# Transformer block: sparse attention, gated recurrence, gated merge, and squared-ReLU MLP

A Trainium2 kernel in raw Bass, and a series of changes to it. Each change is traced through the code, then its result is given.

SP streams weight units into the four slots of `w_raw`; ACT makes the high part `w_hi`, Pool the low part `w_lo`, and PE forms each product from three matmuls per chunk into a PSUM bank. Outside the gated merge, ACT or DVE then empties the bank and counts it on `lin_evac`, while PE counts finished products on `group_done`. The block runs modulation and a first norm, the projections, the gated recurrence over `BH` heads, attention over `AH` heads, a gated merge of both branches, an output projection with a second norm, and an MLP in two halves. Long stretches are hardware loops whose semaphore targets grow with the loop index. All ordering between engines comes from explicit semaphore waits.

## The inputs

The reference program's inputs, by name, type and shape:

~~~text
x: float32 [1, 512, 1024]
c: float32 [1, 1024]
w_ada: float32 [1, 1024, 6144]
b_ada: float32 [1, 6144]
norm1_g: float32 [1, 1024]
w_in: float32 [1, 1024, 5444]
q_lat_norm_g: float32 [1, 256]
w_uq: float32 [1, 256, 512]
w_uq_idx: float32 [1, 256, 256]
q_norm_g: float32 [1, 64]
k_norm_g: float32 [1, 64]
k_idx_norm_g: float32 [1, 64]
hgrn_lb: float32 [2, 512]
hgrn_o_norm_g: float32 [1, 512]
w_proj_a: float32 [1, 512, 1024]
w_proj_b: float32 [1, 512, 1024]
w_out: float32 [1, 1024, 1024]
norm2_g: float32 [1, 1024]
w_mlp1: float32 [1, 1024, 4096]
b_mlp1: float32 [1, 4096]
w_mlp2: float32 [1, 4096, 1024]
b_mlp2: float32 [1, 1024]
~~~

## The kernel

This version passes the check below. Parts that the changes do not touch are left out, as marked.

~~~python
from contextlib import ExitStack
import concourse.bass as bass
from concourse import mybir
F32 = mybir.dt.float32
F32R = mybir.dt.float32r
I8 = mybir.dt.int8
ALU = mybir.AluOpType
ACT = mybir.ActivationFunctionType
P = 128
WS = 4
EPS = 1e-6
MASKED = -3.0e38
TAKEN = -3.4028235e38
TAKEN_BELOW = -3.3e38
FORBID = -1.0e30
def hybrid_block(nc, x, c, w_ada, b_ada, norm1_g, w_in, q_lat_norm_g, w_uq, w_uq_idx, q_norm_g,
                 k_norm_g, k_idx_norm_g, hgrn_lb, hgrn_o_norm_g, w_proj_a, w_proj_b, w_out,
                 norm2_g, w_mlp1, b_mlp1, w_mlp2, b_mlp2, out):
    T, D = x.shape[1], x.shape[2]
    KC = D // P
    TB = T // P
    R = q_lat_norm_g.shape[1]
    AW = w_proj_a.shape[1]
    HD = q_norm_g.shape[1]
    AH = AW // HD
    IH = w_uq_idx.shape[2] // HD
    BW = w_proj_b.shape[1]
    BH = BW // P
    DFF = w_mlp1.shape[2]
    TOPK = min(256, T // 4)
    RC, AC, MH = R // P, AW // P, DFF // P // 2
    assert (KC, TB, RC, AC, BH, IH, TOPK) == (8, 4, 2, 4, 4, 4, P) and 2 * HD == P and MH == 16
    C_QLAT = 0
    C_K = C_QLAT + R
    C_V = C_K + AW
    C_KIDX = C_V + AW
    C_WIDX = C_KIDX + HD
    C_B = C_WIDX + IH
    C_GA = C_B + 4 * BW
    C_GB = C_GA + D
# ... lines 41 to 43 left out
    V_BADA = V_B2 + KC
    V_LB = V_BADA + 6 * KC
    V_OG = V_LB + 2 * BH
    V_HQ = V_OG + BH
    V_HK = V_HQ + 1
    assert V_HK == P - 1
    U_KIDX, U_WIDX, U_K, U_UQI, U_V, U_UQ, U_B = 2, 3, 4, 8, 9, 13, 14
    U_M = U_B + 16
    U_O = U_M + 3 * KC
    U_1 = [U_O + KC, U_O + KC + 2 * MH]
    U_2 = [u + MH for u in U_1]
    N_UNITS = U_2[1] + MH
# ... lines 56 to 59 left out
    G = [0]
    for g in groups:
        G.append(G[-1] + g)
    E_O = G[U_M]
    E_1 = [E_O + KC, E_O + 2 * KC + MH]
    E_2 = [e + MH for e in E_1]
    w_in_v = w_in[0].rearrange("(k p) n -> p k n", p=P)
    w_uq_v = w_uq[0].rearrange("(k p) (m n) -> p k m n", p=P, n=P)
    w_uqi_v = w_uq_idx[0].rearrange("(k p) (m n) -> p k m n", p=P, n=P)
    w_pa_v = w_proj_a[0].rearrange("(k p) n -> p k n", p=P)
    w_pb_v = w_proj_b[0].rearrange("(k p) n -> p k n", p=P)
    w_out_v = w_out[0].rearrange("(k p) n -> p k n", p=P)
    w_1_v = w_mlp1[0].rearrange("(k p) n -> p k n", p=P)
# ... lines 73 to 75 left out
    with ExitStack() as ctx:
        base = -(-nc.sbuf_base // 32) * 32
        KB = 1024
        at = {}
        def place(name, offset, shape, dt=F32):
            at[name] = nc.alloc_sbuf_tensor_at(name, shape, dt, offset=base + offset)
            return at[name]
# ... lines 83 to 88 left out
        RB = 96 * KB
# ... lines 90 to 96 left out
        RA = 128 * KB
# ... lines 98 to 110 left out
        RL = 168 * KB
# ... lines 112 to 138 left out
        RC_ = 200 * KB
# ... lines 140 to 153 left out
        EPSC = sc[:, 33:34]
        LBD = sc[:, 34:38]
        A2 = sc[:, 40:48]
        SHIFT1, SCALE1, GATE1, SHIFT2, SCALE2, GATE2 = (mod[:, 8 * i:8 * i + 8] for i in range(6))
        bank = [ctx.enter_context(nc.psum_tensor(f"bank{i}", [P, T], F32)) for i in range(8)]
        def sem(name):
            return ctx.enter_context(nc.semaphore(name))
# ... lines 161 to 185 left out
            sem("ob_ready"))
        logit_done, logit_masked, nmax_ready, exp_done, prob_ready = (
            sem("logit_done"), sem("logit_masked"), sem("nmax_ready"), sem("exp_done"),
            sem("prob_ready"))
        prob_turned, probT_ready, pv_done, oahi_ready, oa_ready = (
            sem("prob_turned"), sem("probT_ready"), sem("pv_done"), sem("oahi_ready"), sem("oa_ready"))
        gates_ready, merged_ready = sem("gates_ready"), sem("merged_ready")
        u_hi_ready, u_ready = sem("u_hi_ready"), sem("u_ready")
        y_turned, out_staged = sem("y_turned"), sem("out_staged")
        out_written = [sem("out_written0"), sem("out_written1")]
        block = ctx.enter_context(nc.Block())
        ds = bass.ds
        OFF_Q = [P * b * (b + 1) // 2 for b in range(TB)]
        OFF_K = [0, 512, 896, 1152]
        @block.sync
        def _(sp):
            for k in range(TB):
                sp.dma_start(x_nat[:, k], x[0, k * P:(k + 1) * P, :]).then_inc(x_loaded, 16)
            for k in range(KC):
                if k >= 4:
                    sp.wait_ge(ada_used, k - 3)
                sp.dma_start(ada_raw[:, k % 4], w_ada_v[0, k]).then_inc(ada_loaded[k % 4], 16)
            def load(n, slot, halves):
                if not isinstance(n, int) or n >= WS:
                    sp.wait_ge(lo_ready, n - WS + 1)
                for dst, src in halves:
                    sp.dma_start(dst, src).then_inc(w_loaded[slot], 16)
            def columns(view, slot, start, k0=0):
                return [(w_raw[:, slot, j:j + 4], view[:, k0 + j:k0 + j + 4, start]) for j in (0, 4)]
            load(0, 0, columns(w_in_v, 0, ds(C_QLAT, P)))
# ... lines 216 to 238 left out
                    s = (U_M + 3 * m + 2) % WS
                    at_m = (4 * i + m) * P
                    sp.compute_val(at_m * 4)
                    load(12 * i + (U_M + 3 * m + 2), s,
                         [(w_raw[:, s, 0:4], w_pa_v[:, :, ds(at_m, P)]),
                          (w_raw[:, s, 4:8], w_pb_v[:, :, ds(at_m, P)])])
            with sp.Fori(0, 2) as i:
                for j in range(4):
                    s = (U_O + j) % WS
                    load(4 * i + (U_O + j), s, columns(w_out_v, s, ds(((4 * i + j) * P), P)))
            for half in range(2):
                with sp.Fori(0, 4) as i:
                    for j in range(4):
                        s = (U_1[half] + j) % WS
                        load(4 * i + (U_1[half] + j), s,
                             columns(w_1_v, s, ds(((4 * i + (MH * half + j)) * P), P)))
                with sp.Fori(0, 4) as i:
                    for j in range(4):
                        s = (U_2[half] + j) % WS
                        load(4 * i + (U_2[half] + j), s,
                             columns(w_2_v, s, ds(((2 * i + j // 2) * P), P), MH * half + 8 * (j % 2)))
            for m in range(KC):
                sp.wait_ge(out_staged, m + 1)
                sp.dma_start(out_v[m], o_stage[:, m % 2]).then_inc(out_written[m % 2], 16)
            for b in range(2):
                sp.wait_ge(out_written[b], 16 * KC // 2)
        @block.gpsimd
        def _(pool):
            steps = [0]
            def step(ins):
                steps[0] += 1
                ins.then_inc(consts_step, 1)
                pool.wait_ge(consts_step, steps[0])
            step(nc.gpsimd.memset(ident[:], 0.0))
            step(nc.gpsimd.affine_select(out=ident[:], in_=ident[:], compare_op=ALU.not_equal, fill=1.0,
                                         base=0, pattern=[[-1, P]], channel_multiplier=1))
            step(nc.gpsimd.memset(ones[:], 1.0))
            step(nc.gpsimd.memset(EPSC, EPS))
            step(nc.gpsimd.memset(twins[:], 0.0))
            step(nc.gpsimd.memset(twins[0:HD, 0:HD], 1.0))
            step(nc.gpsimd.memset(twins[HD:P, HD:P], 1.0))
            step(nc.gpsimd.memset(causal[:], 0.0))
            step(nc.gpsimd.affine_select(out=causal[:], in_=causal[:], compare_op=ALU.is_ge, fill=MASKED,
                                         base=0, pattern=[[-1, P]], channel_multiplier=1))
            step(nc.gpsimd.memset(lvl_mask[:], 0.0))
            for l in range(7):
                H = 1 << l
# ... lines 286 to 288 left out
                for cm, b0, st in ((1, 0, -2 * H), (-1, H - 1, 2 * H)):
# ... lines 290 to 292 left out
                    if l < 6 or cm > 0:
                        step(last)
            last.then_inc(consts_ready, 1)
            def split_lo(n, s):
                pool.wait_ge(hi_ready, n + 1)
                nc.gpsimd.tensor_tensor(w_lo[:, s], w_raw[:, s], w_hi[:, s].bitcast(F32),
                                        ALU.subtract).then_inc(lo_ready, 1)
            with pool.Fori(0, N_UNITS // WS) as i:
                for s in range(WS):
# ... lines 302 to 305 left out
        def _(act):
            own = [0]
            def step(ins):
                own[0] += 1
                ins.then_inc(act_own, 1)
                act.wait_ge(act_own, own[0])
# ... lines 312 to 320 left out
            for r0, src in rows:
                act.dma_start(vec[r0:r0 + src.shape[0], :], src).then_inc(vec_loaded, 16)
            for r0, src in ((V_HQ, q_norm_g), (V_HK, k_norm_g)):
                for j in (0, HD):
                    act.dma_start(vec[r0:r0 + 1, j:j + HD], src).then_inc(vec_loaded, 16)
            for j in (0, HD):
                act.dma_start(sc[j:j + HD, 32:33], k_idx_norm_g.rearrange("a (n o) -> (a n) o", o=1),
                              allow_slow_non_contiguous=True).then_inc(vec_loaded, 16)
            def split_hi(n, s=None):
                if s is None:
                    s = n % WS
                    act.wait_ge(w_loaded[s], 32 * (n // WS + 1))
                nc.scalar.activation(w_hi[:, s], w_raw[:, s], ACT.Copy).then_inc(hi_ready, 1)
            def take(g, dst, b=None):
                act.wait_ge(group_done, g + 1)
                nc.scalar.activation(dst, bank[g % 2][:dst.shape[0]], ACT.Copy).then_inc(lin_evac, 1)
# ... lines 337 to 340 left out
            def square(src, buf=sq):
                s = nsq[0]
                nsq[0] += 1
                if s >= 2:
                    act.wait_ge(sq_summed, s - 1)
                nc.scalar.activation(buf[:, s % 2], src, ACT.Square).then_inc(sq_ready, 1)
# ... lines 347 to 350 left out
            def root(j, s_last, dst, width):
                act.wait_ge(sq_summed, s_last + 1)
                nc.scalar.activation(dst, bank[6 + j % 2][:], ACT.Sqrt, scale=1.0 / width,
                                     bias=EPSC).then_inc(rt_ready, 1)
# ... lines 355 to 396 left out
            def relus(qb):
                n = (qb + 1) * P
                for h in range(IH):
                    s = nrel[0]
                    nrel[0] += 1
                    act.wait_ge(score_done, s + 1)
                    if s >= 2:
                        act.wait_ge(rel_used, s - 1)
                    nc.scalar.activation(rel[:, s % 2, 0:n], bank[2 + h][:, 0:n], ACT.Relu,
                                         scale=HD ** -0.5 * IH ** -0.5).then_inc(rel_ready, 1)
# ... lines 407 to 420 left out
            def b_blocks(part):
                with act.Fori(0, 2) as i:
                    for j in range(4):
                        g = G[U_B] + 8 * part + j
                        act.wait_ge(group_done, 4 * i + (g + 1))
                        nc.scalar.activation(bT[:, ds(4 * i + (8 * part + j), 1)].rearrange("p o t -> p (o t)"),
                                             bank[g % 2][:], ACT.Copy).then_inc(lin_evac, 1)
                        n = U_B + 8 * part + j + WS
                        act.wait_ge(w_loaded[n % WS], 32 * i + 32 * (n // WS + 1))
                        split_hi(None, n % WS)
# ... lines 431 to 436 left out
            b_blocks(1)
            act.wait_ge(lin_evac, G[U_M])
            for sb in range(TB):
                act.wait_ge(i_turned, sb + 1)
                nc.scalar.activation(i_nat[:, sb], bank[2 + sb][:], ACT.Copy).then_inc(i_ready, 1)
            act.wait_ge(rt_used, 1 + 2 * AC)
            for h in range(BH):
                if h >= 1:
                    act.wait_ge(obhi_ready, h)
                    act.wait_ge(ob_ready, h)
                nc.scalar.activation(hg_t[:], bT[:, h], ACT.Sigmoid).then_inc(hg_sig, 1)
                nc.scalar.activation(bT[:, BH + h], bT[:, BH + h], ACT.Sigmoid).then_inc(hg_sig, 1)
                act.wait_ge(hg_gated, 2 * h + 1)
                nc.scalar.activation(hg_t[:], bT[:, 3 * BH + h], ACT.Sigmoid).then_inc(hg_sig, 1)
                act.wait_ge(ks_turned, h + 1)
                nc.scalar.activation(hg_kn[:], bank[6][:], ACT.Copy).then_inc(kn_ready, 1)
# ... lines 453 to 455 left out
                nc.scalar.activation(hg_qk[:, 1], bank[7][:], ACT.Sqrt, scale=1.0 / P,
                                     bias=EPSC).then_inc(ort_ready, 1)
                act.wait_ge(o_ready, h + 1)
                nc.scalar.activation(ob_hi[:, h], hg_t[:], ACT.Copy).then_inc(obhi_ready, 1)
# ... lines 460 to 475 left out
                        nc.scalar.activation(prT[:, OFF_K[kb]:OFF_K[kb] + w], bank[2 + kb][:, kb * P:T],
                                             ACT.Copy).then_inc(probT_ready, 1)
                    if (h - 1) % 2 == 1:
                        j = (h - 1) // 2
                        act.wait_ge(pv_done, h)
                        nc.scalar.activation(oa_hi[:, j], bank[j % 2][:], ACT.Copy).then_inc(oahi_ready, 1)
            act.wait_ge(ob_ready, BH)
            with act.Fori(0, 2) as i:
                for m in range(4):
                    for j in range(2):
                        src = w_ada_v[ds(i + 1, 1), 2 * m + j].rearrange("o p n -> p (o n)")
                        act.wait_ge(ada_used, 8 * i + (8 + 2 * m + j - 1))
                        act.dma_start(ada_raw[:, 2 + j], src).then_inc(ada_loaded[2 + j], 16)
                    for j in range(3):
                        n = U_M + 3 * m + j
                        act.wait_ge(group_done, 16 * i + G[n + 1])
                        if j < 2:
                            if j == 0:
                                act.wait_ge(merged_ready, 4 * i + max(m - 1, 0))
                            dst = (sig_a, sig_b)[j]
                            nc.scalar.activation(dst[:, m % 2], bank[4 * (m % 2) + j][:],
                                                 ACT.Sigmoid).then_inc(gates_ready, 1)
                        n4 = n + WS
                        act.wait_ge(w_loaded[n4 % WS], 96 * i + 32 * (n4 // WS + 1))
                        split_hi(None, n4 % WS)
            for m in range(KC):
                act.wait_ge(lin_evac, E_O + m + 1)
                square(xT[:, m], sq_o)
                split_hi(U_O + m + WS)
            root(11, 26, rt_o[:], D)
            for k in range(KC):
                act.wait_ge(t_ready, KC + RC + k + 1)
                nc.scalar.activation(h_hi[:, k], tmp[:, k % 2], ACT.Identity,
                                     bias=SHIFT2[:, k:k + 1]).then_inc(t_hi, 1)
            for half in range(2):
                with act.Fori(0, 4) as i:
                    for j in range(4):
                        n = U_1[half] + j
                        act.wait_ge(group_done, 4 * i + G[n + 1])
                        act.wait_ge(u_ready, 4 * i + max(MH * half + j - 1, 0))
                        nc.scalar.activation(relu_u[:, j % 2], bank[G[n] % 2][:], ACT.Relu,
                                             bias=col[:, ds(4 * i + (V_B1 + MH * half + j), 1)]
                                             ).then_inc(lin_evac, 1)
                        act.wait_ge(lin_evac, 4 * i + (E_1[half] + j + 1))
                        nc.scalar.activation(u_hi[:, ds(4 * i + j, 1)].rearrange("p o t -> p (o t)"),
                                             relu_u[:, j % 2], ACT.Square).then_inc(u_hi_ready, 1)
                        act.wait_ge(w_loaded[n % WS], 32 * i + 32 * (n // WS + 2))
                        split_hi(None, n % WS)
# ... lines 524 to 536 left out
        def _(dve):
            own = [0]
            def step(ins):
                own[0] += 1
                ins.then_inc(dve_own, 1)
                dve.wait_ge(dve_own, own[0])
            v = nc.vector
            dve.wait_ge(consts_ready, 1)
            dve.wait_ge(col_ready, 1)
            step(v.tensor_tensor(CA, CS, col[:, V_C:V_C + KC], ALU.mult))
            dve.wait_ge(vec_loaded, 16 * 15)
            step(v.tensor_tensor(LBD, col[:, V_LB:V_LB + BH], col[:, V_LB + BH:V_LB + 2 * BH], ALU.max))
            v.tensor_tensor(LBC, col[:, V_LB:V_LB + BH], LBD, ALU.subtract)
            v.tensor_tensor(OML, col[:, V_LB + BH:V_LB + 2 * BH], LBD, ALU.subtract).then_inc(lb_ready, 1)
            def ada_sum(acc, k, slot, loaded):
                dve.wait_ge(ada_loaded[slot], loaded)
                if k == 0:
                    v.tensor_scalar(acc, ada_raw[:, slot], CA[:, 0:1], None, ALU.mult).then_inc(ada_used, 1)
                else:
                    v.scalar_tensor_tensor(out=acc, in0=ada_raw[:, slot], scalar=CA[:, k:k + 1], in1=acc,
                                           op0=ALU.mult, op1=ALU.add).then_inc(ada_used, 1)
            for k in range(KC):
                if k >= 1:
                    dve.wait_ge(ada_used, k)
                ada_sum(ada_acc[:], k, k % 4, 16 * (k // 4 + 1))
                if k == 3:
                    dve.wait_ge(rt_ready, 1)
                    step(v.reciprocal(rt[:, 0], rt[:, 0]))
            dve.wait_ge(mod_turned, 1)
# ... lines 566 to 570 left out
            nt = [0]
            def scaled(src, g, rr):
                s = nt[0]
                nt[0] += 1
                if s >= 2:
                    dve.wait_ge(t_lo, s - 1)
                v.scalar_tensor_tensor(out=tmp[:, s % 2], in0=src, scalar=g, in1=rr, op0=ALU.mult,
                                       op1=ALU.mult).then_inc(t_ready, 1)
                return s
            def lows(s, shift, hi, lo):
                dve.wait_ge(t_hi, s + 1)
                if shift is None:
                    v.tensor_tensor(lo, tmp[:, s % 2], hi.bitcast(F32), ALU.subtract).then_inc(t_lo, 1)
                else:
                    v.scalar_tensor_tensor(out=lo, in0=tmp[:, s % 2], scalar=shift, in1=hi.bitcast(F32),
                                           op0=ALU.add, op1=ALU.subtract).then_inc(t_lo, 1)
            def norm_split(src, gains, rr, shifts, hi, lo, n):
                prev = None
                for k in range(n + 1):
                    if k < n:
                        s = scaled(src[:, k], gains[:, k:k + 1], rr)
                    if prev is not None:
                        kk = k - 1
                        lows(prev, None if shifts is None else shifts[:, kk:kk + 1], hi[:, kk], lo[:, kk])
                    prev = s
# ... lines 596 to 599 left out
            def head_norm(j, dst, g, rr):
                dve.wait_ge(rt_ready, j + 1)
                step(v.reciprocal(rr, rr))
                v.scalar_tensor_tensor(out=dst, in0=dst, scalar=g, in1=rr, op0=ALU.mult,
                                       op1=ALU.mult).then_inc(rt_used, 1)
# ... lines 605 to 649 left out
            for h in range(BH):
# ... lines 651 to 667 left out
                def taken(l):
                    dve.wait_ge(lvl_done, 8 * h + l + 2)
                    src = bank[2 + (l + 1) % 2][:].rearrange("p (b t) -> p b t", b=TB)
                    dst = hg_at[:].rearrange("p (b t) -> p b t", b=TB)
                    if l < 0:
                        v.tensor_tensor(dst, src, ident[:].unsqueeze(1).to_broadcast([P, TB, P]),
                                        ALU.mult).then_inc(lvl_taken, 1)
                    else:
                        dve.wait_ge(lvl_taken, 8 * h + l + 1)
                        v.copy_predicated(dst, lvl_mask[:, l].unsqueeze(1).to_broadcast([P, TB, P]),
                                          src).then_inc(lvl_taken, 1)
                for l in range(7):
                    H = 1 << l
                    def halves(t):
                        w = t.rearrange("p (b two h) -> p b two h", two=2, h=H)
                        return w[:, :, 0, :], w[:, :, 1, :]
# ... lines 684 to 693 left out
                    taken(l - 1)
                taken(6)
                dve.wait_ge(lvl_done, 8 * h + 8)
                v.tensor_tensor(hg_k[:], hg_k[:], hg_e[:], ALU.mult).then_inc(ks_ready, 1)
                step(v.tensor_tensor(q, q, f, ALU.mult))
                for b in range(TB - 1):
                    dve.wait_ge(kv_done, (TB - 1) * (h + 1))
                    kv = bank[4][:, b * P:(b + 1) * P]
                    if b == 0:
                        v.tensor_copy(hg_s[:, 0], kv).then_inc(s_ready, 1)
                    else:
                        dve.wait_ge(s_ready, (TB - 1) * h + b)
                        v.scalar_tensor_tensor(out=hg_s[:, b], in0=hg_s[:, b - 1],
# ... lines 707 to 714 left out
                v.tensor_tensor(ob_lo[:, h], hg_t[:], ob_hi[:, h].bitcast(F32),
                                ALU.subtract).then_inc(ob_ready, 1)
            for h in range(AH + 1):
                if h < AH:
# ... lines 719 to 729 left out
                    v.tensor_scalar(smx[:, 1, h], smx[:, 0, h], -(HD ** -0.5), None,
                                    ALU.mult).then_inc(nmax_ready, 1)
                if h >= 2 and h % 2 == 0:
                    j = h // 2 - 1
                    dve.wait_ge(oahi_ready, j + 1)
                    v.tensor_tensor(oa_lo[:, j], bank[j % 2][:], oa_hi[:, j].bitcast(F32),
                                    ALU.subtract).then_inc(oa_ready, 1)
                if h < AH:
                    dve.wait_ge(exp_done, TB * (h + 1))
                    step(v.reciprocal(smx[:, 2, h], smx[:, 2, h]))
                    for qb in range(TB):
                        p = pr[:, h % 2, OFF_Q[qb]:OFF_Q[qb] + (qb + 1) * P]
                        v.tensor_scalar(p, p, smx[:, 2, h, qb:qb + 1], None,
                                        ALU.mult).then_inc(prob_ready, 1)
            with dve.Fori(0, 2) as i:
                for m in range(4):
                    for j in range(2):
                        k = 2 * m + j
                        dve.wait_ge(ada_loaded[2 + j], 64 * i + (32 + 16 * (m + 1)))
                        dve.wait_ge(ada_used, 8 * i + (8 + k))
                        acc = ada_acc2[:, ds(i, 1)].rearrange("p o n -> p (o n)")
                        if k == 0:
                            v.tensor_scalar(acc, ada_raw[:, 2 + j], CA[:, 0:1], None,
                                            ALU.mult).then_inc(ada_used, 1)
                        else:
                            v.scalar_tensor_tensor(out=acc, in0=ada_raw[:, 2 + j], scalar=CA[:, k:k + 1],
                                                   in1=acc, op0=ALU.mult, op1=ALU.add).then_inc(ada_used, 1)
                    dve.wait_ge(gates_ready, 8 * i + (2 * m + 2))
                    dve.wait_ge(group_done, 16 * i + G[U_M + 3 * m + 3])
                    b = 4 * (m % 2)
# ... lines 760 to 772 left out
                    v.tensor_tensor(ml, sig_a[:, m % 2], mh.bitcast(F32),
                                    ALU.subtract).then_inc(merged_ready, 1)
            own[0] += 32
            dve.wait_ge(ada_used, 24)
            dve.wait_ge(mod_turned, 2)
            step(v.tensor_tensor(mod[:, 2 * KC:], bank[2][:, 0:4 * KC], col[:, V_BADA + 2 * KC:V_BADA + 6 * KC],
# ... lines 779 to 782 left out
            for m in range(KC):
                g = G[U_O + m]
                dve.wait_ge(group_done, g + 1)
                v.scalar_tensor_tensor(out=xT[:, m], in0=bank[g % 2][:], scalar=GATE1[:, m:m + 1],
                                       in1=xT[:, m], op0=ALU.mult, op1=ALU.add).then_inc(lin_evac, 1)
            dve.wait_ge(rt_ready, 12)
            step(v.reciprocal(rt_o[:], rt_o[:]))
            norm_split(xT, A2, rt_o[:], SHIFT2, h_hi, h_lo, KC)
            dve.wait_ge(t_lo, 2 * KC + RC)
            for half in range(2):
                with dve.Fori(0, 4) as i:
                    for j in range(4):
                        own0 = own[0] + j
                        dve.wait_ge(lin_evac, 4 * i + (E_1[half] + j + 1))
                        v.tensor_tensor(sqr_u[:, j % 2], relu_u[:, j % 2], relu_u[:, j % 2],
                                        ALU.mult).then_inc(dve_own, 1)
                        dve.wait_ge(dve_own, 4 * i + (own0 + 1))
                        dve.wait_ge(u_hi_ready, 4 * i + (16 * half + j + 1))
                        v.tensor_tensor(u_lo[:, ds(4 * i + j, 1)].rearrange("p o t -> p (o t)"),
                                        sqr_u[:, j % 2],
                                        u_hi[:, ds(4 * i + j, 1)].rearrange("p o t -> p (o t)").bitcast(F32),
                                        ALU.subtract).then_inc(u_ready, 1)
                own[0] += 16
                for m in range(KC):
                    dve.wait_ge(group_done, G[U_2[half]] + 2 * m + 2)
                    if half == 0:
                        step(v.tensor_scalar(sqr_u[:, m % 2], bank[m % 2][:],
                                             col[:, V_B2 + m:V_B2 + m + 1], GATE2[:, m:m + 1], ALU.add,
                                             ALU.mult))
                        v.tensor_tensor(xT[:, m], xT[:, m], sqr_u[:, m % 2], ALU.add).then_inc(lin_evac, 1)
                    else:
                        dve.wait_ge(lin_evac, E_2[0] + KC)
                        v.scalar_tensor_tensor(out=xT[:, m], in0=bank[m % 2][:], scalar=GATE2[:, m:m + 1],
                                               in1=xT[:, m], op0=ALU.mult, op1=ALU.add).then_inc(lin_evac, 1)
        @block.tensor
        def _(pe):
            mm = nc.tensor.matmul
            def product(slot, b, rhs_hi, rhs_lo, js, first=True, last=True, before=None):
                n = len(js)
                for i, j in enumerate(js):
                    if before:
                        before(i)
                    f, l = first and i == 0, last and i == n - 1
                    mm(bank[b][:], w_hi[:, slot, j], rhs_hi(i), start=f, stop=False)
                    mm(bank[b][:], w_hi[:, slot, j], rhs_lo(i), start=False, stop=False)
                    end = mm(bank[b][:], w_lo[:, slot, j], rhs_hi(i), start=False, stop=l)
                end.then_inc(group_done, 1)
            def h_rhs(t):
                return lambda k: t[:, k]
            def unit(n, before=None):
                g = G[n]
                pe.wait_ge(lo_ready, n + 1)
                if g >= 2:
                    pe.wait_ge(lin_evac, g - 1)
                product(n % WS, g % 2, h_rhs(h_hi), h_rhs(h_lo), range(KC), before=before)
            pe.wait_ge(consts_ready, 1)
            pe.wait_ge(vec_loaded, 16 * 15)
            nc.tensor.transpose(bank[0][:, 0:P], vec[:], ident[:]).then_inc(vec_turned, 1)
            ns = [0]
            def sum_square(j, first, last, ones_, buf=sq):
                s = ns[0]
                ns[0] += 1
                pe.wait_ge(sq_ready, s + 1)
                if first and j >= 2:
                    pe.wait_ge(rt_ready, j - 1)
                mm(bank[6 + j % 2][:], ones_[:], buf[:, s % 2], start=first, stop=last
                   ).then_inc(sq_summed, 1)
            def sum_squares(j, n, ones_):
                for i in range(n):
                    sum_square(j, i == 0, i == n - 1, ones_)
            pe.wait_ge(x_loaded, 16 * TB)
            for k in range(KC):
                if k >= 4:
                    pe.wait_ge(xT_ready, k - 3)
                for b in range(TB):
                    end = nc.tensor.transpose(bank[2 + k % 4][:, b * P:(b + 1) * P],
                                              x_nat[:, b, k * P:(k + 1) * P], ident[:])
                end.then_inc(x_turned, 1)
                if k:
                    sum_square(0, k == 1, False, ones)
            sum_square(0, False, True, ones)
            pe.wait_ge(ada_used, KC)
            for j in range(2 * KC):
                end = mm(bank[1][:, j:j + 1], ada_acc[:, j * P:(j + 1) * P], ones[:, 0:1], start=True,
                         stop=True)
            end.then_inc(mod_turned, 1)
            pe.wait_ge(mod_ready, 1)
            unit(0, before=lambda k: pe.wait_ge(t_lo, k + 1))
            for n in (1, 2, 3, 4):
                unit(n)
# ... lines 873 to 881 left out
            pe.wait_ge(lo_ready, U_UQI + 1)
            pe.wait_ge(t_lo, KC + RC)
            for m in range(2):
                g = G[U_UQI] + m
                pe.wait_ge(lin_evac, g - 1)
                product(U_UQI % WS, g % 2, h_rhs(lat_hi), h_rhs(lat_lo), [4 * k + m for k in range(RC)])
            for j in range(AC):
                sum_squares(3 + j, 1, twins)
            nscore = [0]
            def scores(qb):
                n = (qb + 1) * P
                for h in range(IH):
                    r = HD * (h % 2)
                    s = nscore[0]
                    nscore[0] += 1
                    if s >= IH:
                        pe.wait_ge(rel_ready, s - IH + 1)
                    mm(bank[2 + h][:, 0:n], qiT[r:r + HD, h // 2, qb * P:(qb + 1) * P], kiT[r:r + HD, 0:n],
                       start=True, stop=True).then_inc(score_done, 1)
            unit(9)
            pe.wait_ge(lin_evac, 10)
            pe.wait_ge(rt_used, 1)
            pe.wait_ge(wi_ready, 1)
# ... lines 905 to 921 left out
            def b_blocks(part):
                with pe.Fori(0, 2) as i:
                    for j in range(4):
                        n = U_B + 8 * part + j
                        g = G[n]
                        pe.wait_ge(lo_ready, 4 * i + (n + 1))
                        pe.wait_ge(lin_evac, 4 * i + (g - 1))
                        product(n % WS, g % 2, h_rhs(h_hi), h_rhs(h_lo), range(KC))
# ... lines 930 to 942 left out
            for h in range(BH):
# ... lines 944 to 965 left out
                for b in range(TB - 1):
                    t = slice(b * P, (b + 1) * P)
                    mm(bank[4][:, t], hg_kn[:, t], i_nat[:, b, h * P:(h + 1) * P], start=True,
                       stop=True).then_inc(kv_done, 1)
                pe.wait_ge(lvl_taken, 8 * h + 8)
                pe.wait_ge(s_ready, (TB - 1) * (h + 1))
# ... lines 972 to 981 left out
                if h:
                    pe.wait_ge(ort_ready, h)
                mm(bank[7][:], ones[:], hg_qk[:, 0], start=True, stop=True).then_inc(osq_summed, 1)
            pe.wait_ge(ob_ready, BH)
            pe.wait_ge(rt_used, 1 + 2 * AC)
            for h in range(AH + 1):
                if h < AH:
                    r = HD * (h % 2)
                    for qb in range(TB):
# ... lines 991 to 994 left out
                        mm(bank[6 + i % 2][:, 0:n], qT[r:r + HD, h // 2, qb * P:(qb + 1) * P],
                           kT[r:r + HD, h // 2, 0:n], start=True, stop=True).then_inc(logit_done, 1)
                if h >= 1:
                    g = h - 1
# ... lines 999 to 1009 left out
                    if j >= 2:
                        pe.wait_ge(oa_ready, j - 1)
                    for kb in range(TB):
                        pe.wait_ge(probT_ready, TB * g + kb + 1)
                        w = T - kb * P
                        end = mm(bank[j % 2][r:r + HD, kb * P:T], v_nat[:, kb, g * HD:(g + 1) * HD],
                                 prT[:, OFF_K[kb]:OFF_K[kb] + w], start=kb == 0, stop=kb == TB - 1)
                    end.then_inc(pv_done, 1)
            pe.wait_ge(oa_ready, AC)
            with pe.Fori(0, 2) as i:
                for m in range(4):
                    b = 4 * (m % 2)
                    n = U_M + 3 * m
                    pe.wait_ge(merged_ready, 4 * i + max(m - 1, 0))
                    pe.wait_ge(lo_ready, 12 * i + (n + 1))
                    product(n % WS, b, h_rhs(h_hi), h_rhs(h_lo), range(KC))
                    pe.wait_ge(lo_ready, 12 * i + (n + 2))
                    product((n + 1) % WS, b + 1, h_rhs(h_hi), h_rhs(h_lo), range(KC))
                    pe.wait_ge(lo_ready, 12 * i + (n + 3))
                    product((n + 2) % WS, b + 2, h_rhs(oa_hi), h_rhs(oa_lo), range(0, 4))
                    product((n + 2) % WS, b + 3, h_rhs(ob_hi), h_rhs(ob_lo), range(4, 8))
            pe.wait_ge(merged_ready, KC)
            pe.wait_ge(ada_used, 24)
            for j in range(4 * KC):
                end = mm(bank[2][:, j:j + 1], ada_acc2[:, j // 16, (j % 16) * P:(j % 16 + 1) * P],
                         ones[:, 0:1], start=True, stop=True)
            end.then_inc(mod_turned, 1)
            for m in range(KC):
                n = U_O + m
                g = G[n]
                pe.wait_ge(lin_evac, E_O + m - 1)
                pe.wait_ge(lo_ready, n + 1)
                product(n % WS, g % 2, h_rhs(m_hi), h_rhs(m_lo), range(KC))
                if m:
                    sum_square(11, m == 1, False, ones, sq_o)
            sum_square(11, False, True, ones, sq_o)
            pe.wait_ge(t_lo, KC + RC + KC)
            for half in range(2):
                pe.wait_ge(lin_evac, E_1[half])
                with pe.Fori(0, 4) as i:
                    for j in range(4):
                        n = U_1[half] + j
                        g = G[n]
                        pe.wait_ge(lo_ready, 4 * i + (n + 1))
                        pe.wait_ge(lin_evac, 4 * i + (E_1[half] + j - 1))
                        product(n % WS, g % 2, h_rhs(h_hi), h_rhs(h_lo), range(KC))
                pe.wait_ge(u_ready, 16 * (half + 1))
                def down(i, js=range(4)):
                    for j in js:
                        n = U_2[half] + j
                        pe.wait_ge(lo_ready, 4 * i + (n + 1))
                        if j % 2 == 0:
                            pe.wait_ge(lin_evac, 2 * i + (E_2[half] + j // 2 - 1))
                        off = 8 * (j % 2)
                        product(n % WS, j // 2, lambda k, o=off: u_hi[:, o + k], lambda k, o=off: u_lo[:, o + k],
                                range(8), first=j % 2 == 0, last=j % 2 == 1)
                with pe.Fori(0, 4) as i:
                    down(i)
            for m in range(KC):
                pe.wait_ge(lin_evac, E_2[1] + m + 1)
                if m >= 2:
                    pe.wait_ge(out_staged, m - 1)
# ... lines 1072 to 1075 left out
_INS = ['x', 'c', 'w_ada', 'b_ada', 'norm1_g', 'w_in', 'q_lat_norm_g', 'w_uq', 'w_uq_idx', 'q_norm_g',
        'k_norm_g', 'k_idx_norm_g', 'hgrn_lb', 'hgrn_o_norm_g', 'w_proj_a', 'w_proj_b', 'w_out',
        'norm2_g', 'w_mlp1', 'b_mlp1', 'w_mlp2', 'b_mlp2']
def kernel(**inputs):
# ... lines 1080 to 1084 left out
    for name in _INS:
        a = np.ascontiguousarray(inputs[name])
        arrays[f"in_{name}"] = a
        args.append(nc.dram_tensor(f"in_{name}", a.shape, mybir.dt.from_np(a.dtype),
                                   kind="ExternalInput").ap())
    out = nc.dram_tensor("out", inputs["x"].shape, F32, kind="ExternalOutput").ap()
# ... lines 1091 to 1093 left out
~~~

## The check

Each version is built for the chip and then run in the instruction-level simulator with its race detector on. The run must end, and the outputs must be finite and agree with the reference within bounds. A version can fail by a data race (a PSUM bank conflict among them), a semaphore race, a deadlock, NaN or inf, wrong values, a read of memory that it has not written, or a refusal by the build. The simulator fills memory that was never written with NaN and refuses most reads of bytes that still belong to an earlier tile.

## Change 1, to the kernel above

~~~diff
--- before.py
+++ after.py
@@ -242,6 +242,13 @@
                     load(12 * i + (U_M + 3 * m + 2), s,
                          [(w_raw[:, s, 0:4], w_pa_v[:, :, ds(at_m, P)]),
                           (w_raw[:, s, 4:8], w_pb_v[:, :, ds(at_m, P)])])
+                    if m == 0:
+                        sp.wait_ge(ob_ready, BH)
+                    g_ada = (i + 1)
+                    for j in range(2):
+                        sp.wait_ge(ada_used, 8 * i + (8 + 2 * m + j - 1))
+                        sp.dma_start(ada_raw[:, 2 + j], w_ada_v[ds(g_ada, 1), 2 * m + j].rearrange(
+                            "o p n -> p (o n)")).then_inc(ada_loaded[2 + j], 16)
             with sp.Fori(0, 2) as i:
                 for j in range(4):
                     s = (U_O + j) % WS
@@ -272,11 +279,11 @@
             step(nc.gpsimd.memset(ident[:], 0.0))
             step(nc.gpsimd.affine_select(out=ident[:], in_=ident[:], compare_op=ALU.not_equal, fill=1.0,
                                          base=0, pattern=[[-1, P]], channel_multiplier=1))
-            step(nc.gpsimd.memset(ones[:], 1.0))
-            step(nc.gpsimd.memset(EPSC, EPS))
+            nc.gpsimd.memset(ones[:], 1.0)
+            nc.gpsimd.memset(EPSC, EPS)
             step(nc.gpsimd.memset(twins[:], 0.0))
-            step(nc.gpsimd.memset(twins[0:HD, 0:HD], 1.0))
-            step(nc.gpsimd.memset(twins[HD:P, HD:P], 1.0))
+            nc.gpsimd.memset(twins[0:HD, 0:HD], 1.0)
+            nc.gpsimd.memset(twins[HD:P, HD:P], 1.0).then_inc(consts_ready, 1)
             step(nc.gpsimd.memset(causal[:], 0.0))
             step(nc.gpsimd.affine_select(out=causal[:], in_=causal[:], compare_op=ALU.is_ge, fill=MASKED,
                                          base=0, pattern=[[-1, P]], channel_multiplier=1))
@@ -479,13 +486,8 @@
                         j = (h - 1) // 2
                         act.wait_ge(pv_done, h)
                         nc.scalar.activation(oa_hi[:, j], bank[j % 2][:], ACT.Copy).then_inc(oahi_ready, 1)
-            act.wait_ge(ob_ready, BH)
             with act.Fori(0, 2) as i:
                 for m in range(4):
-                    for j in range(2):
-                        src = w_ada_v[ds(i + 1, 1), 2 * m + j].rearrange("o p n -> p (o n)")
-                        act.wait_ge(ada_used, 8 * i + (8 + 2 * m + j - 1))
-                        act.dma_start(ada_raw[:, 2 + j], src).then_inc(ada_loaded[2 + j], 16)
                     for j in range(3):
                         n = U_M + 3 * m + j
                         act.wait_ge(group_done, 16 * i + G[n + 1])
@@ -541,7 +543,7 @@
                 ins.then_inc(dve_own, 1)
                 dve.wait_ge(dve_own, own[0])
             v = nc.vector
-            dve.wait_ge(consts_ready, 1)
+            dve.wait_ge(consts_ready, 2)
             dve.wait_ge(col_ready, 1)
             step(v.tensor_tensor(CA, CS, col[:, V_C:V_C + KC], ALU.mult))
             dve.wait_ge(vec_loaded, 16 * 15)
@@ -697,7 +699,7 @@
                 v.tensor_tensor(hg_k[:], hg_k[:], hg_e[:], ALU.mult).then_inc(ks_ready, 1)
                 step(v.tensor_tensor(q, q, f, ALU.mult))
                 for b in range(TB - 1):
-                    dve.wait_ge(kv_done, (TB - 1) * (h + 1))
+                    dve.wait_ge(kv_done, (TB - 1) * h + b + 1)
                     kv = bank[4][:, b * P:(b + 1) * P]
                     if b == 0:
                         v.tensor_copy(hg_s[:, 0], kv).then_inc(s_ready, 1)
@@ -835,21 +837,9 @@
                 if g >= 2:
                     pe.wait_ge(lin_evac, g - 1)
                 product(n % WS, g % 2, h_rhs(h_hi), h_rhs(h_lo), range(KC), before=before)
-            pe.wait_ge(consts_ready, 1)
+            pe.wait_ge(consts_ready, 2)
             pe.wait_ge(vec_loaded, 16 * 15)
             nc.tensor.transpose(bank[0][:, 0:P], vec[:], ident[:]).then_inc(vec_turned, 1)
-            ns = [0]
-            def sum_square(j, first, last, ones_, buf=sq):
-                s = ns[0]
-                ns[0] += 1
-                pe.wait_ge(sq_ready, s + 1)
-                if first and j >= 2:
-                    pe.wait_ge(rt_ready, j - 1)
-                mm(bank[6 + j % 2][:], ones_[:], buf[:, s % 2], start=first, stop=last
-                   ).then_inc(sq_summed, 1)
-            def sum_squares(j, n, ones_):
-                for i in range(n):
-                    sum_square(j, i == 0, i == n - 1, ones_)
             pe.wait_ge(x_loaded, 16 * TB)
             for k in range(KC):
                 if k >= 4:
@@ -858,9 +848,17 @@
                     end = nc.tensor.transpose(bank[2 + k % 4][:, b * P:(b + 1) * P],
                                               x_nat[:, b, k * P:(k + 1) * P], ident[:])
                 end.then_inc(x_turned, 1)
-                if k:
-                    sum_square(0, k == 1, False, ones)
-            sum_square(0, False, True, ones)
+            ns = [0]
+            def sum_squares(j, n, ones_, buf=sq):
+                for i in range(n):
+                    s = ns[0]
+                    ns[0] += 1
+                    pe.wait_ge(sq_ready, s + 1)
+                    if i == 0 and j >= 2:
+                        pe.wait_ge(rt_ready, j - 1)
+                    mm(bank[6 + j % 2][:], ones_[:], buf[:, s % 2], start=i == 0, stop=i == n - 1
+                       ).then_inc(sq_summed, 1)
+            sum_squares(0, KC, ones)
             pe.wait_ge(ada_used, KC)
             for j in range(2 * KC):
                 end = mm(bank[1][:, j:j + 1], ada_acc[:, j * P:(j + 1) * P], ones[:, 0:1], start=True,
@@ -1040,12 +1038,9 @@
                 pe.wait_ge(lin_evac, E_O + m - 1)
                 pe.wait_ge(lo_ready, n + 1)
                 product(n % WS, g % 2, h_rhs(m_hi), h_rhs(m_lo), range(KC))
-                if m:
-                    sum_square(11, m == 1, False, ones, sq_o)
-            sum_square(11, False, True, ones, sq_o)
+            sum_squares(11, KC, ones, sq_o)
             pe.wait_ge(t_lo, KC + RC + KC)
             for half in range(2):
-                pe.wait_ge(lin_evac, E_1[half])
                 with pe.Fori(0, 4) as i:
                     for j in range(4):
                         n = U_1[half] + j
~~~

The change moves the late `ada_raw` loads from ACT to SP, drops some waits between constant memsets, refines the `kv_done` wait, groups the sum-of-squares matmuls after their loops, and removes PE's `lin_evac` wait at `E_1[half]`. Two things are to be checked: whether every `sq_summed` wait in `square` can be met, and whether `lin_evac` still guards each bank that a `U_1` product overwrites.

`root(11, 26, rt_o[:], D)` puts the `U_O` squares at indices 19 to 26. At m = 2 `square` waits for `sq_summed` at 20, which PE now raises only after its eight products. ACT's split of unit `U_O + 6` stands behind that wait, and PE's product m = 6 needs that unit's `lo_ready`: a closed circle.

In half 1, DVE's last `U_2[0]` column and ACT's first `relu_u` now raise `lin_evac` in either order, so reaching `E_1[1]` no longer means `bank[1]` was read.

Pool's constants come before both. The `twins[HD:P, HD:P]` memset is no longer in `step`, and the `causal` memset follows with no wait. The Trainium skill, page "GPSIMD Engine Reference", says consecutive Pool instructions do not order the Q7 cores. Core 0 takes the first sixteen partitions of an instruction, 64 to 79 in the `twins` memset. In `causal`, which starts at partition 0, core 4 takes 64 to 79 and may begin while core 0 still writes there. Two cores write the same partitions unordered.

Verdict: it fails with a data race.

Result: the version failed with a data race.

~~~text
RaceCondition: Serialization hazard (Pool instruction with Q7 core 0 writing SBUF partitions 64-79 then Pool instruction with Q7 core 4 writing SBUF partitions 64-79): the earlier instruction is Pool instruction #12 and engine Pool is only synchronized with Pool instructions through #10 when the current instruction issues; two Q7 cores both reading, or both writing, the same 16 SBUF partitions at the same time can corrupt data and hang the Pool engine (seen on trn2 hardware). Make the Pool engine wait for the earlier instruction's completion before it issues the current one.
Earlier instruction:
I-840 :  PL Memset out=[dt.float32@twins_104_set+8256:[[128, 64], [1, 64]]] mode=Const constant=1065353216  update:S[consts_ready]++1
Current instruction:
[cut]
~~~

## Change 2, to the kernel above

~~~diff
--- before.py
+++ after.py
@@ -63,6 +63,7 @@
     E_O = G[U_M]
     E_1 = [E_O + KC, E_O + 2 * KC + MH]
     E_2 = [e + MH for e in E_1]
+    T_U = 2 * KC + RC
     w_in_v = w_in[0].rearrange("(k p) n -> p k n", p=P)
     w_uq_v = w_uq[0].rearrange("(k p) (m n) -> p k m n", p=P, n=P)
     w_uqi_v = w_uq_idx[0].rearrange("(k p) (m n) -> p k m n", p=P, n=P)
@@ -189,8 +190,9 @@
             sem("prob_ready"))
         prob_turned, probT_ready, pv_done, oahi_ready, oa_ready = (
             sem("prob_turned"), sem("probT_ready"), sem("pv_done"), sem("oahi_ready"), sem("oa_ready"))
-        gates_ready, merged_ready = sem("gates_ready"), sem("merged_ready")
-        u_hi_ready, u_ready = sem("u_hi_ready"), sem("u_ready")
+        gates_ready = sem("gates_ready")
+        merged_ready = sem("merged_ready")
+        u_hi_ready = sem("u_hi_ready")
         y_turned, out_staged = sem("y_turned"), sem("out_staged")
         out_written = [sem("out_written0"), sem("out_written1")]
         block = ctx.enter_context(nc.Block())
@@ -491,7 +493,7 @@
                         act.wait_ge(group_done, 16 * i + G[n + 1])
                         if j < 2:
                             if j == 0:
-                                act.wait_ge(merged_ready, 4 * i + max(m - 1, 0))
+                                act.wait_ge(merged_ready, 4 * i + (m + 1))
                             dst = (sig_a, sig_b)[j]
                             nc.scalar.activation(dst[:, m % 2], bank[4 * (m % 2) + j][:],
                                                  ACT.Sigmoid).then_inc(gates_ready, 1)
@@ -512,7 +514,7 @@
                     for j in range(4):
                         n = U_1[half] + j
                         act.wait_ge(group_done, 4 * i + G[n + 1])
-                        act.wait_ge(u_ready, 4 * i + max(MH * half + j - 1, 0))
+                        act.wait_ge(t_lo, 4 * i + (T_U + MH * half + j - 1))
                         nc.scalar.activation(relu_u[:, j % 2], bank[G[n] % 2][:], ACT.Relu,
                                              bias=col[:, ds(4 * i + (V_B1 + MH * half + j), 1)]
                                              ).then_inc(lin_evac, 1)
@@ -733,7 +735,7 @@
                     j = h // 2 - 1
                     dve.wait_ge(oahi_ready, j + 1)
                     v.tensor_tensor(oa_lo[:, j], bank[j % 2][:], oa_hi[:, j].bitcast(F32),
-                                    ALU.subtract).then_inc(oa_ready, 1)
+                                    ALU.subtract).then_inc(oa_ready if j < 2 else merged_ready, 1)
                 if h < AH:
                     dve.wait_ge(exp_done, TB * (h + 1))
                     step(v.reciprocal(smx[:, 2, h], smx[:, 2, h]))
@@ -801,7 +803,7 @@
                         v.tensor_tensor(u_lo[:, ds(4 * i + j, 1)].rearrange("p o t -> p (o t)"),
                                         sqr_u[:, j % 2],
                                         u_hi[:, ds(4 * i + j, 1)].rearrange("p o t -> p (o t)").bitcast(F32),
-                                        ALU.subtract).then_inc(u_ready, 1)
+                                        ALU.subtract).then_inc(t_lo, 1)
                 own[0] += 16
                 for m in range(KC):
                     dve.wait_ge(group_done, G[U_2[half]] + 2 * m + 2)
@@ -1015,12 +1017,11 @@
                         end = mm(bank[j % 2][r:r + HD, kb * P:T], v_nat[:, kb, g * HD:(g + 1) * HD],
                                  prT[:, OFF_K[kb]:OFF_K[kb] + w], start=kb == 0, stop=kb == TB - 1)
                     end.then_inc(pv_done, 1)
-            pe.wait_ge(oa_ready, AC)
             with pe.Fori(0, 2) as i:
                 for m in range(4):
                     b = 4 * (m % 2)
                     n = U_M + 3 * m
-                    pe.wait_ge(merged_ready, 4 * i + max(m - 1, 0))
+                    pe.wait_ge(merged_ready, 4 * i + (m + 1))
                     pe.wait_ge(lo_ready, 12 * i + (n + 1))
                     product(n % WS, b, h_rhs(h_hi), h_rhs(h_lo), range(KC))
                     pe.wait_ge(lo_ready, 12 * i + (n + 2))
@@ -1028,7 +1029,7 @@
                     pe.wait_ge(lo_ready, 12 * i + (n + 3))
                     product((n + 2) % WS, b + 2, h_rhs(oa_hi), h_rhs(oa_lo), range(0, 4))
                     product((n + 2) % WS, b + 3, h_rhs(ob_hi), h_rhs(ob_lo), range(4, 8))
-            pe.wait_ge(merged_ready, KC)
+            pe.wait_ge(merged_ready, KC + 2)
             pe.wait_ge(ada_used, 24)
             for j in range(4 * KC):
                 end = mm(bank[2][:, j:j + 1], ada_acc2[:, j // 16, (j % 16) * P:(j % 16 + 1) * P],
@@ -1043,7 +1044,7 @@
                 if m:
                     sum_square(11, m == 1, False, ones, sq_o)
             sum_square(11, False, True, ones, sq_o)
-            pe.wait_ge(t_lo, KC + RC + KC)
+            pe.wait_ge(t_lo, T_U)
             for half in range(2):
                 pe.wait_ge(lin_evac, E_1[half])
                 with pe.Fori(0, 4) as i:
@@ -1053,7 +1054,7 @@
                         pe.wait_ge(lo_ready, 4 * i + (n + 1))
                         pe.wait_ge(lin_evac, 4 * i + (E_1[half] + j - 1))
                         product(n % WS, g % 2, h_rhs(h_hi), h_rhs(h_lo), range(KC))
-                pe.wait_ge(u_ready, 16 * (half + 1))
+                pe.wait_ge(t_lo, T_U + MH * (half + 1))
                 def down(i, js=range(4)):
                     for j in js:
                         n = U_2[half] + j
~~~

The change drops `u_ready` in favour of `t_lo`, counts the last two `oa_lo` writes on `merged_ready`, removes PE's wait for `oa_ready` at `AC` and shifts the later counts. Two things are to be checked: whether all of `oa_lo` is written and `bank[1]` is free when PE's merge loop first uses them, and whether `t_lo` counts from `T_U` stand for the intended `u_lo` writes.

DVE's subtract for `oa_lo[:, j]` reads `bank[j % 2]`. The diff lets j = 2 and 3 raise `merged_ready` to 1 and 2. PE's first loop wait, `4 * i + (m + 1)`, is 1 at i = 0, m = 0, which orders PE only after j = 2, the read of `bank[0]`. The first product fills `bank[0]`; the second, at `b + 1`, writes `bank[1]` after a wait on `lo_ready` alone, fed by Pool. DVE's j = 3 subtract, held for `oahi_ready` at 4, may still be reading `bank[1]`. The Trainium skill, page "PSUM — Partial Sum Buffer", says that two engines in one bank and quadrant collide without arbitration. `oa_lo[:, 3]`, read by the third product, is equally unguarded but is reached after that write.

`t_lo` reaches 8 + 2 + 8 = 18, which is `T_U`, before the MLP, then rises once per `u_lo` write, all on DVE. ACT's waits, two units back, and PE's waits at 34 and 50 hold. They come after the merge loop, where the banks have already collided.

Verdict: it fails with a data race.

Result: the version failed with a data race.

~~~text
PsumBankConflict: PSUM bank conflict (core 0): PE WRITE(bank1) and the earlier DVE READ(bank1) both use PSUM bank 1, partitions 0-31, and nothing orders them: the earlier instruction is DVE instruction #489 and engine PE is only synchronized with DVE instructions through #488. Two engines may not access one 2048-byte PSUM bank within the same 32-partition quadrant at the same time, reads included and whether or not their bytes overlap (here partitions 0-127 on DVE and 0-127 on PE): the bank is one single-ported RAM per partition and the hardware does not arbitrate. On trn2 the NEFF runs to completion and NRT reports TRAINIUM_NC_ERROR_TYPE_PSUM_COLLISION (NRT_EXEC_COMPLETED_WITH_ERR, code 1004), a colliding read can return corrupted data and a colliding Activation or DVE write is mostly dropped; measured for every pairing of a PE write, an Activation read or write and a DVE read or write in one block, clean across quadrants and across banks. Order the two with a semaphore wait, or put them on different banks. (neuron-cc's scheduler fences such pairs, in a pass concourse does not run; Tile serializes the accesses to each PSUM bank.)
[cut]
~~~

## Change 3, to the kernel above

~~~diff
--- before.py
+++ after.py
@@ -1045,7 +1045,6 @@
             sum_square(11, False, True, ones, sq_o)
             pe.wait_ge(t_lo, KC + RC + KC)
             for half in range(2):
-                pe.wait_ge(lin_evac, E_1[half])
                 with pe.Fori(0, 4) as i:
                     for j in range(4):
                         n = U_1[half] + j
~~~

The change removes PE's wait for `lin_evac` to reach `E_1[half]` before the first MLP loop of each half, leaving the wait inside the loop. Two things are to be checked: whether `lin_evac` at `E_1[half] + j - 1` means the bank being overwritten has been read, and whether ACT and DVE increments of `lin_evac` keep the order those counts assume.

`U_1` products alternate between `bank[0]` and `bank[1]`, each waiting for `lin_evac` at `E_1[half] + j - 1` plus 4i. For half 0, `E_1[0]` is `E_O` + 8: ACT's square m = 7 waits for that count and PE's last `sum_square` waits for the square, so both banks are read. For half 1, `E_1[1]` is `E_2[0]` + 8. DVE's columns m = 6 and m = 7 read `bank[0]` and `bank[1]` and raise the count to `E_1[1]` - 1 and `E_1[1]`; PE's j = 0 product waits only for the former.

After j = 0, ACT's `relu_u` write waits for `group_done` and for `u_ready` at 15; neither counts DVE's column 7. ACT may then be the one that raises `lin_evac` to `E_1[1]`. PE's j = 1 wait for `E_1[1]` passes on either engine's increment and no longer says which came. If it was ACT's, PE has taken both banks while DVE still reads column 7 from `bank[1]`.

Verdict: it fails with a semaphore race.

Result: the version failed with a semaphore race.

~~~text
SemaphoreRace: Activation (I-1809) increments semaphore 132:lin_evac from 66 to 67 and is not ordered after PE (I-5662)'s wait for it >= 66, which can be met by DVE (I-3254) (incremented it to 66) and also by this update: on hardware the wait may pass after either.
~~~

## Change 4, to the kernel above

~~~diff
--- before.py
+++ after.py
@@ -63,6 +63,7 @@
     E_O = G[U_M]
     E_1 = [E_O + KC, E_O + 2 * KC + MH]
     E_2 = [e + MH for e in E_1]
+    T_U = 2 * KC + RC
     w_in_v = w_in[0].rearrange("(k p) n -> p k n", p=P)
     w_uq_v = w_uq[0].rearrange("(k p) (m n) -> p k m n", p=P, n=P)
     w_uqi_v = w_uq_idx[0].rearrange("(k p) (m n) -> p k m n", p=P, n=P)
@@ -189,8 +190,9 @@
             sem("prob_ready"))
         prob_turned, probT_ready, pv_done, oahi_ready, oa_ready = (
             sem("prob_turned"), sem("probT_ready"), sem("pv_done"), sem("oahi_ready"), sem("oa_ready"))
-        gates_ready, merged_ready = sem("gates_ready"), sem("merged_ready")
-        u_hi_ready, u_ready = sem("u_hi_ready"), sem("u_ready")
+        gates_ready = sem("gates_ready")
+        merged_ready = sem("merged_ready")
+        u_hi_ready = sem("u_hi_ready")
         y_turned, out_staged = sem("y_turned"), sem("out_staged")
         out_written = [sem("out_written0"), sem("out_written1")]
         block = ctx.enter_context(nc.Block())
@@ -491,7 +493,7 @@
                         act.wait_ge(group_done, 16 * i + G[n + 1])
                         if j < 2:
                             if j == 0:
-                                act.wait_ge(merged_ready, 4 * i + max(m - 1, 0))
+                                act.wait_ge(merged_ready, 4 * i + (m + 1))
                             dst = (sig_a, sig_b)[j]
                             nc.scalar.activation(dst[:, m % 2], bank[4 * (m % 2) + j][:],
                                                  ACT.Sigmoid).then_inc(gates_ready, 1)
@@ -512,7 +514,7 @@
                     for j in range(4):
                         n = U_1[half] + j
                         act.wait_ge(group_done, 4 * i + G[n + 1])
-                        act.wait_ge(u_ready, 4 * i + max(MH * half + j - 1, 0))
+                        act.wait_ge(t_lo, 4 * i + (T_U + MH * half + j - 1))
                         nc.scalar.activation(relu_u[:, j % 2], bank[G[n] % 2][:], ACT.Relu,
                                              bias=col[:, ds(4 * i + (V_B1 + MH * half + j), 1)]
                                              ).then_inc(lin_evac, 1)
@@ -733,7 +735,7 @@
                     j = h // 2 - 1
                     dve.wait_ge(oahi_ready, j + 1)
                     v.tensor_tensor(oa_lo[:, j], bank[j % 2][:], oa_hi[:, j].bitcast(F32),
-                                    ALU.subtract).then_inc(oa_ready, 1)
+                                    ALU.subtract).then_inc(oa_ready if j < 2 else merged_ready, 1)
                 if h < AH:
                     dve.wait_ge(exp_done, TB * (h + 1))
                     step(v.reciprocal(smx[:, 2, h], smx[:, 2, h]))
@@ -801,7 +803,7 @@
                         v.tensor_tensor(u_lo[:, ds(4 * i + j, 1)].rearrange("p o t -> p (o t)"),
                                         sqr_u[:, j % 2],
                                         u_hi[:, ds(4 * i + j, 1)].rearrange("p o t -> p (o t)").bitcast(F32),
-                                        ALU.subtract).then_inc(u_ready, 1)
+                                        ALU.subtract).then_inc(t_lo, 1)
                 own[0] += 16
                 for m in range(KC):
                     dve.wait_ge(group_done, G[U_2[half]] + 2 * m + 2)
@@ -1015,12 +1017,12 @@
                         end = mm(bank[j % 2][r:r + HD, kb * P:T], v_nat[:, kb, g * HD:(g + 1) * HD],
                                  prT[:, OFF_K[kb]:OFF_K[kb] + w], start=kb == 0, stop=kb == TB - 1)
                     end.then_inc(pv_done, 1)
-            pe.wait_ge(oa_ready, AC)
+            pe.wait_ge(merged_ready, 2)
             with pe.Fori(0, 2) as i:
                 for m in range(4):
                     b = 4 * (m % 2)
                     n = U_M + 3 * m
-                    pe.wait_ge(merged_ready, 4 * i + max(m - 1, 0))
+                    pe.wait_ge(merged_ready, 4 * i + (m + 1))
                     pe.wait_ge(lo_ready, 12 * i + (n + 1))
                     product(n % WS, b, h_rhs(h_hi), h_rhs(h_lo), range(KC))
                     pe.wait_ge(lo_ready, 12 * i + (n + 2))
@@ -1043,7 +1045,7 @@
                 if m:
                     sum_square(11, m == 1, False, ones, sq_o)
             sum_square(11, False, True, ones, sq_o)
-            pe.wait_ge(t_lo, KC + RC + KC)
+            pe.wait_ge(t_lo, T_U)
             for half in range(2):
                 pe.wait_ge(lin_evac, E_1[half])
                 with pe.Fori(0, 4) as i:
@@ -1053,7 +1055,7 @@
                         pe.wait_ge(lo_ready, 4 * i + (n + 1))
                         pe.wait_ge(lin_evac, 4 * i + (E_1[half] + j - 1))
                         product(n % WS, g % 2, h_rhs(h_hi), h_rhs(h_lo), range(KC))
-                pe.wait_ge(u_ready, 16 * (half + 1))
+                pe.wait_ge(t_lo, T_U + MH * (half + 1))
                 def down(i, js=range(4)):
                     for j in js:
                         n = U_2[half] + j
~~~

The change replaces `u_ready` with `t_lo`, counts the last two `oa_lo` writes on `merged_ready`, and adjusts waits in ACT and PE to the shared counts. Two things are to be checked: whether the `merged_ready` waits in the merge loops free the right banks and `sig_a`/`sig_b` slots, and whether `merged_ready` at `KC` means every merge has finished before PE writes `bank[2]`.

DVE alone raises `merged_ready`: `oa_lo` columns 2 and 3 bring it to 1 and 2, and merge k = 4i + m to k + 3. The loop wait `4 * i + (m + 1)` is k + 1, the count of merge k - 2, the last user of those four banks and of slot `m % 2`. The wait at 2 before PE's loop frees `bank[0]` and `bank[1]` for k = 0.

After the loop PE waits for `merged_ready` at `KC`, 8, which merge 5 reaches. `pe.wait_ge(ada_used, 24)` needs the second sum at the head of merge 7, and that sum, in DVE's strict FIFO, waits for the first, so merge 6, the last reader of `bank[2]`, is over. Merge 7 itself, on banks 4 to 7, is not ordered. The first `U_O` product reads all eight columns of `m_hi` and `m_lo`; its other waits, `lin_evac` at `E_O - 1` and `lo_ready`, do not count merge 7. PE can read column 7 of `m_hi` before DVE has written it.

Verdict: it fails with a data race.

Result: the version failed with a data race.

~~~text
RaceCondition: Single-core race (core 0)
READ(m_hi_95) without proper synchronization with prior op WRITE(m_hi_95) which is DVE instruction #544, but this READ is only synchronized with DVE instructions through #540.
Prior Instruction I-3075 : DVE TensorCopy out=[dt.float32r@m_hi_95_set:R[DVE_tmp_3082][[4096, 128], [1, 512]]] in=[dt.float32@sig_a_71_set+512:[[1024, 128], [1, 512]]]  update:S[dve_own]++1
Current Instruction I-5177 :  PE Matmult out=[dt.float32@bank0_set:[[512, 128], [1, 512]]] in=[dt.float32r@m_hi_95_set+3584:[[4096, 128], [1, 512]], dt.float32r@w_hi_50_set+2944:[[4096, 128], [1, 128]]] start_tensor_calc=False stop_tensor_calc=False tile_size=(128, 128) tile_position=(0, 0) 
~~~

## Change 5, to the kernel above

~~~diff
--- before.py
+++ after.py
@@ -63,6 +63,7 @@
     E_O = G[U_M]
     E_1 = [E_O + KC, E_O + 2 * KC + MH]
     E_2 = [e + MH for e in E_1]
+    T_U = 2 * KC + RC
     w_in_v = w_in[0].rearrange("(k p) n -> p k n", p=P)
     w_uq_v = w_uq[0].rearrange("(k p) (m n) -> p k m n", p=P, n=P)
     w_uqi_v = w_uq_idx[0].rearrange("(k p) (m n) -> p k m n", p=P, n=P)
@@ -189,8 +190,9 @@
             sem("prob_ready"))
         prob_turned, probT_ready, pv_done, oahi_ready, oa_ready = (
             sem("prob_turned"), sem("probT_ready"), sem("pv_done"), sem("oahi_ready"), sem("oa_ready"))
-        gates_ready, merged_ready = sem("gates_ready"), sem("merged_ready")
-        u_hi_ready, u_ready = sem("u_hi_ready"), sem("u_ready")
+        gates_ready = sem("gates_ready")
+        merged_ready = sem("merged_ready")
+        u_hi_ready = sem("u_hi_ready")
         y_turned, out_staged = sem("y_turned"), sem("out_staged")
         out_written = [sem("out_written0"), sem("out_written1")]
         block = ctx.enter_context(nc.Block())
@@ -491,7 +493,7 @@
                         act.wait_ge(group_done, 16 * i + G[n + 1])
                         if j < 2:
                             if j == 0:
-                                act.wait_ge(merged_ready, 4 * i + max(m - 1, 0))
+                                act.wait_ge(merged_ready, 4 * i + (m + 1))
                             dst = (sig_a, sig_b)[j]
                             nc.scalar.activation(dst[:, m % 2], bank[4 * (m % 2) + j][:],
                                                  ACT.Sigmoid).then_inc(gates_ready, 1)
@@ -512,7 +514,7 @@
                     for j in range(4):
                         n = U_1[half] + j
                         act.wait_ge(group_done, 4 * i + G[n + 1])
-                        act.wait_ge(u_ready, 4 * i + max(MH * half + j - 1, 0))
+                        act.wait_ge(t_lo, 4 * i + (T_U + MH * half + j - 1))
                         nc.scalar.activation(relu_u[:, j % 2], bank[G[n] % 2][:], ACT.Relu,
                                              bias=col[:, ds(4 * i + (V_B1 + MH * half + j), 1)]
                                              ).then_inc(lin_evac, 1)
@@ -733,7 +735,7 @@
                     j = h // 2 - 1
                     dve.wait_ge(oahi_ready, j + 1)
                     v.tensor_tensor(oa_lo[:, j], bank[j % 2][:], oa_hi[:, j].bitcast(F32),
-                                    ALU.subtract).then_inc(oa_ready, 1)
+                                    ALU.subtract).then_inc(oa_ready if j < 2 else merged_ready, 1)
                 if h < AH:
                     dve.wait_ge(exp_done, TB * (h + 1))
                     step(v.reciprocal(smx[:, 2, h], smx[:, 2, h]))
@@ -801,7 +803,7 @@
                         v.tensor_tensor(u_lo[:, ds(4 * i + j, 1)].rearrange("p o t -> p (o t)"),
                                         sqr_u[:, j % 2],
                                         u_hi[:, ds(4 * i + j, 1)].rearrange("p o t -> p (o t)").bitcast(F32),
-                                        ALU.subtract).then_inc(u_ready, 1)
+                                        ALU.subtract).then_inc(t_lo, 1)
                 own[0] += 16
                 for m in range(KC):
                     dve.wait_ge(group_done, G[U_2[half]] + 2 * m + 2)
@@ -1015,12 +1017,12 @@
                         end = mm(bank[j % 2][r:r + HD, kb * P:T], v_nat[:, kb, g * HD:(g + 1) * HD],
                                  prT[:, OFF_K[kb]:OFF_K[kb] + w], start=kb == 0, stop=kb == TB - 1)
                     end.then_inc(pv_done, 1)
-            pe.wait_ge(oa_ready, AC)
+            pe.wait_ge(merged_ready, 2)
             with pe.Fori(0, 2) as i:
                 for m in range(4):
                     b = 4 * (m % 2)
                     n = U_M + 3 * m
-                    pe.wait_ge(merged_ready, 4 * i + max(m - 1, 0))
+                    pe.wait_ge(merged_ready, 4 * i + (m + 1))
                     pe.wait_ge(lo_ready, 12 * i + (n + 1))
                     product(n % WS, b, h_rhs(h_hi), h_rhs(h_lo), range(KC))
                     pe.wait_ge(lo_ready, 12 * i + (n + 2))
@@ -1028,7 +1030,7 @@
                     pe.wait_ge(lo_ready, 12 * i + (n + 3))
                     product((n + 2) % WS, b + 2, h_rhs(oa_hi), h_rhs(oa_lo), range(0, 4))
                     product((n + 2) % WS, b + 3, h_rhs(ob_hi), h_rhs(ob_lo), range(4, 8))
-            pe.wait_ge(merged_ready, KC)
+            pe.wait_ge(merged_ready, KC + 2)
             pe.wait_ge(ada_used, 24)
             for j in range(4 * KC):
                 end = mm(bank[2][:, j:j + 1], ada_acc2[:, j // 16, (j % 16) * P:(j % 16 + 1) * P],
@@ -1043,7 +1045,7 @@
                 if m:
                     sum_square(11, m == 1, False, ones, sq_o)
             sum_square(11, False, True, ones, sq_o)
-            pe.wait_ge(t_lo, KC + RC + KC)
+            pe.wait_ge(t_lo, T_U)
             for half in range(2):
                 pe.wait_ge(lin_evac, E_1[half])
                 with pe.Fori(0, 4) as i:
@@ -1053,7 +1055,7 @@
                         pe.wait_ge(lo_ready, 4 * i + (n + 1))
                         pe.wait_ge(lin_evac, 4 * i + (E_1[half] + j - 1))
                         product(n % WS, g % 2, h_rhs(h_hi), h_rhs(h_lo), range(KC))
-                pe.wait_ge(u_ready, 16 * (half + 1))
+                pe.wait_ge(t_lo, T_U + MH * (half + 1))
                 def down(i, js=range(4)):
                     for j in js:
                         n = U_2[half] + j
~~~

The change replaces `u_ready` with `t_lo`, moves the last two `oa_lo` increments to `merged_ready`, and offsets the `merged_ready` waits, ending at `KC + 2`. Two things are to be checked: whether `4 * i + (m + 1)` covers the merge that frees each bank and gate slot in both iterations, and whether `t_lo` counts above `T_U` come only from the intended `u_lo` writes.

DVE alone raises `merged_ready`: the subtracts for `oa_lo` columns 2 and 3 bring it to 1 and 2, and merge k = 4i + m brings it to k + 3. PE waits for 2 before its loop, so `bank[0]`, `bank[1]` and `oa_lo` are ready. The loop wait `4 * i + (m + 1)` is k + 1, the count of merge k - 2, the last user of those four banks and of slot `m % 2` in `sig_a` and `sig_b`: 5 at i = 1, m = 0 is merge 2. `KC + 2` is 10, merge 7, so `m_hi` and `m_lo` are complete.

`lows` raises `t_lo` 8 + 2 + 8 = 18 times, which is `T_U`, and DVE waits for that before its MLP loop. Each `u_lo` write then adds one. ACT's unit u waits for `T_U` + u - 1, so units through u - 2 are done and `relu_u[:, j % 2]` is free. PE's waits at 34 and 50 stand for 16 and 32 `u_lo` writes.

Verdict: it passes the check.

Result: the version passed the check.
